# A change to a kernel

A Trainium2 kernel in raw Bass. Each change is traced through the code before it is run; then its result is given, and at the end why.

## The inputs

From the reference program:

~~~python
D_MODEL = 1024
BATCH = 1
SEQ = 1024
DEPTH = 1
DEC_BATCH = 8
DEC_SEQ = 8
PAST_LEN = 2048
PAGE_SIZE = 128
H_ATT = 8
DH_ATT = 64
H_IDX = 8
D_IDX = 64
TOPK_MAX = 256
Q_BLOCK = 128
LRU_W = 512
LRU_BLOCKS = 8
LRU_BS = LRU_W // LRU_BLOCKS
CONV_W = 4
LRU_C = 8.0
H_MEM = 4
DH_MEM = 128
N_MEM = 256
D_FF = 2816
N_BRANCH = 3
EPS = 1e-6
IN_SIZES = (H_ATT * DH_ATT, H_ATT * DH_ATT, H_ATT * DH_ATT, H_IDX * D_IDX, D_IDX, H_IDX,
            LRU_W, LRU_W, H_MEM * DH_MEM, N_BRANCH * D_MODEL)
D_IN = sum(IN_SIZES)
kernel_name = "hybrid_dsa_rglru_memxattn_macaron_step"
~~~

The reference program's inputs, by name, type and shape:

~~~text
x_prompt: float32 [1, 1024, 1024]
x_sample: float32 [8, 8, 1024]
cache_k: float32 [1, 160, 128, 8, 64]
cache_v: float32 [1, 160, 128, 8, 64]
cache_kidx: float32 [1, 160, 128, 64]
page_table: int32 [8, 16]
cache_mem_k: float32 [1, 8, 256, 4, 128]
cache_mem_v: float32 [1, 8, 256, 4, 128]
state_conv: float32 [1, 8, 3, 512]
state_h: float32 [1, 8, 512]
mem_prompt: float32 [1, 256, 1024]
norm_ffn1_g: float32 [1, 1024]
w_ffn1_in: float32 [1, 1024, 5632]
w_ffn1_out: float32 [1, 2816, 1024]
norm_mix_g: float32 [1, 1024]
w_in: float32 [1, 1024, 6728]
q_norm_g: float32 [1, 64]
k_norm_g: float32 [1, 64]
w_attn_o: float32 [1, 512, 1024]
conv_w: float32 [1, 4, 512]
conv_b: float32 [1, 512]
lru_wa: float32 [1, 8, 64, 64]
lru_ba: float32 [1, 512]
lru_wi: float32 [1, 8, 64, 64]
lru_bi: float32 [1, 512]
lru_lambda: float32 [1, 512]
w_lru_o: float32 [1, 512, 1024]
norm_mem_g: float32 [1, 1024]
w_mem_kv: float32 [1, 1024, 1024]
mem_q_norm_g: float32 [1, 128]
mem_k_norm_g: float32 [1, 128]
w_mem_o: float32 [1, 512, 1024]
w_out: float32 [1, 1024, 1024]
norm_ffn2_g: float32 [1, 1024]
w_ffn2_in: float32 [1, 1024, 5632]
w_ffn2_out: float32 [1, 2816, 1024]
~~~

## The kernel

This version passes the check below. Parts that the changes do not touch are left out, as marked.

~~~python
from contextlib import ExitStack, contextmanager
import numpy as np
import concourse.bass as bass
from concourse import mybir
F32 = mybir.dt.float32
F32R = mybir.dt.float32r
BF16 = mybir.dt.bfloat16
I32 = mybir.dt.int32
ALU = mybir.AluOpType
ACT = mybir.ActivationFunctionType
AX = mybir.AxisListType
P = 128
# ... lines 13 to 47 left out
class Memory:
# ... lines 49 to 51 left out
    def at(self, name, shape, dt, offset):
        self.n += 1
        return self.nc.alloc_sbuf_tensor_at(f"{name}_{self.n}", shape, dt, offset=offset)
@contextmanager
def phase(nc):
    given = []
    def sem(name):
        given.append(nc.alloc_semaphore(name=name))
# ... lines 60 to 70 left out
def transposes_pe(pe, nc, jobs, ident, bank, ready, evicted, done):
    for n, job in enumerate(jobs):
# ... lines 73 to 77 left out
        for src in job["src"]:
            rows, cols = src.shape
            mm = pe.transpose(bank[n % len(bank)][0:cols, at:at + rows], src, ident[0:rows, 0:rows])
            at += job.get("step", rows)
        mm.then_inc(done, 1)
def transposes_evict(eng, copy, jobs, which, bank, done, evicted):
    for n, job in enumerate(jobs):
# ... lines 85 to 97 left out
class Operands:
# ... lines 99 to 104 left out
    def __init__(self, sem, mem, bank, bank_t, x, gain, ones, ident, tag, first_bank, small, hi_order=HI_ORDER, lo_order=LO_ORDER):
        self.bank, self.bank_t, self.x, self.gain, self.ones, self.ident = bank, bank_t, x, gain, ones, ident
# ... lines 107 to 109 left out
        for s, (t0, w) in enumerate(HV):
            self.f.append(mem.at(f"op_f{s}{tag}", [P, 2 * OPS, 4, w], F32, AT_H + self.BASE[s]))
            self.r.append(mem.at(f"op_r{s}{tag}", [P, 2 * OPS, 4, w], F32R, AT_H + self.BASE[s]))
# ... lines 113 to 235 left out
class Feed:
# ... lines 237 to 239 left out
    def __init__(self, sem, mem, bank, bank_t, ops, x, raw, w_hi, w_lo, w_in, w_out, tag, start=FIRST, turned=0):
        self.bank, self.bank_t, self.ops, self.x = bank, bank_t, ops, x
# ... lines 242 to 278 left out
    def pairs(self, i):
        return self.few_pairs.get(i, (0, 2, 4, 6))
# ... lines 281 to 400 left out
    def down(self, pe, i, hooks, after=None):
# ... lines 402 to 666 left out
def decoder_step(nc, I, O):
    ctx = ExitStack()
    with ctx:
        mem = Memory(nc)
        bank_t = ctx.enter_context(nc.psum_tensor("bank", [P, 8, 512], F32))
        bank = [bank_t[:, b, :] for b in range(8)]
# ... lines 673 to 697 left out
        with phase(nc) as sem:
# ... lines 699 to 720 left out
            with nc.Block() as block:
                @block.sync
                def _(sp):
# ... lines 724 to 727 left out
                def _(pool):
# ... lines 729 to 733 left out
                def _(pe):
# ... lines 735 to 737 left out
                def _(act):
# ... lines 739 to 742 left out
                def _(dve):
# ... lines 744 to 753 left out
        with phase(nc) as sem:
# ... lines 755 to 777 left out
            with nc.Block() as block:
                @block.sync
                def _(sp):
# ... lines 781 to 786 left out
                def _(pool):
# ... lines 788 to 792 left out
                def _(pe):
# ... lines 794 to 799 left out
                def _(act):
# ... lines 801 to 806 left out
                def _(dve):
# ... lines 808 to 813 left out
def setup_and_feed(nc, sem, mem, bank, feed, x, ident, ones, ones_half, ident16, par, misc, I):
# ... lines 815 to 832 left out
    evicted, late_evicted = sem("evicted"), sem("late_evicted")
    x_rows = I["x_prompt"][0].rearrange("(t p) d -> t p d", p=P)
    s_rows = I["x_sample"].rearrange("b t d -> (b t) d")
    params = [(ROWS[name], n, I[key][0].rearrange(how, c=P) if how else I[key]) for name, n, key, how in (
# ... lines 837 to 842 left out
    jobs = []
    for t, (t0, w) in enumerate(TT):
        for half in range(2):
            jobs.append(dict(
# ... lines 847 to 850 left out
    jobs[0]["needs"].append((made, 3))
    jobs.insert(8, dict(src=[prow[:, :]], dst=par[:, :], psum=lambda b: b[:, 0:N_ROWS],
# ... lines 853 to 856 left out
    def turn(pe, n):
        job = jobs[n]
# ... lines 859 to 868 left out
    def evict(eng, copy, n):
        job = jobs[n]
# ... lines 871 to 883 left out
    def on_sp(sp):
        some_params(sp, 0, len(params))
        for name, key in (("gq", "q_norm_g"), ("gk", "k_norm_g")):
            for half in range(2):
                sp.dma_start(prow[ROWS[name]:ROWS[name] + 1, half * DH:(half + 1) * DH],
                             I[key]).then_inc(rows_loaded, 16)
# ... lines 890 to 1001 left out
def results(nc, sem, mem, bank, feed, x, ident, O):
    early = mem.at("rows_early", [P, D], F32, AT_A + 13312)
    rows = mem.at("rows", [P, 5, D], F32, AT_H)
    turned, evicted = sem("y_turned"), [sem("y_evicted_act"), sem("y_evicted_dve")]
# ... lines 1006 to 1026 left out
    def late_evicted(eng, m):
        if by[m]:
            eng.wait_ge(evicted[1], sum(by[:m + 1]))
        else:
            eng.wait_ge(evicted[0], N0 + m + 1 - sum(by[:m + 1]))
    def late_turn(pe, m):
        for before in range(m - 1, -1, -1):
            if late_bank[before] == late_bank[m]:
                late_evicted(pe, before)
                break
        turn(pe, late_bank[m], *LATE[m])
    def after_down(pe, j):
# ... lines 1039 to 1041 left out
        for m in {5: (0, 1), 6: (2, 3), 7: (4,)}.get(j, ()):
# ... lines 1043 to 1054 left out
    def late_evict(eng, copy, m, me):
        t, half = LATE[m]
        w = TT[t][1]
        if by[m] == me:
            eng.wait_ge(turned, N0 + m + 1)
            copy(rows[0:w, t - 4, half * 512:(half + 1) * 512], bank[late_bank[m]][0:w, :]).then_inc(evicted[me], 1)
# ... lines 1061 to 1081 left out
class NormBehind:
# ... lines 1083 to 1085 left out
        self.bank, self.feed, self.x, self.gain, self.ones, self.hi, self.lo = bank, feed, x, gain, ones, hi, lo
# ... lines 1087 to 1180 left out
    def steps(self, c):
        out = []
        for k in range(KT + 2):
            if k < KT:
                out.append((self.dve_norm, c, k))
            if k >= 2:
                out.append((self.dve_low, c, k - 2))
# ... lines 1188 to 1203 left out
class Indexer:
    def __init__(self):
        self.order = [2, 3, 4, 5, 6, 7, "S"]
        window = {2: (15, 19), 3: (20, 27), 4: (29, 38), 5: (41, 53), 6: (55, 69), 7: (71, 87)}
        self.jobs = []
        self.slots = {}
        self.of_block = {}
        for i in self.order[:-1]:
# ... lines 1212 to 1214 left out
            self.of_block[i] = range(len(self.jobs), len(self.jobs) + len(mine))
            for n, job in enumerate(mine):
                self.slots.setdefault(a + n * (b - a) // len(mine), []).append(len(self.jobs))
                self.jobs.append(job)
# ... lines 1219 to 1226 left out
def mixing_inputs(nc, sem, mem, bank, feed, norm, x, x_kept, h_hi, h_lo, raw, w_hi, w_lo, ident, I, O, scratch, bias, bias_s, rep, misc, column, m_hi, m_lo):
# ... lines 1228 to 1233 left out
    for kind in ("q",) * 4 + ("k",) * 4 + ("qm",) * 4 + ("g",) * 12 + late:
        j = counts.setdefault(kind, 0)
        counts[kind] += 1
        units.append((kind, j, first[kind] + j * P))
    N = len(units)
    staged = [n for n, (kind, _, _) in enumerate(units) if kind in ("q", "k", "qm", "g", "v")]
# ... lines 1240 to 1257 left out
    S = place("S", [P, 2, SEQ], F32, 2 * SEQ * 4)
# ... lines 1259 to 1300 left out
    evicted = sem("mix_evicted")
# ... lines 1302 to 1316 left out
    def dst_of(n):
        kind, j, _ = units[n]
# ... lines 1319 to 1328 left out
    for n in staged:
        s = turn_of[n] % 2
        stores_before.append(counts[s])
# ... lines 1332 to 1360 left out
    def on_sp(sp):
# ... lines 1362 to 1374 left out
        for n in range(N + 2):
# ... lines 1376 to 1414 left out
            if n - 3 in turn_of:
                kind, j, _ = units[n - 3]
# ... lines 1417 to 1499 left out
    def on_pe(pe):
# ... lines 1501 to 1541 left out
        def prompt_dots(m):
            i, h, k0, w = ix.jobs[m]
# ... lines 1544 to 1552 left out
        def turn_v(n):
            j = units[n][1]
            pe.wait_ge(evicted, 3 * (n + 1))
            if j == 0:
                pe.wait_ge(relued, len(ix.jobs))
# ... lines 1558 to 1601 left out
        for q, (n, c) in enumerate(order):
            kind, j, _ = units[n]
# ... lines 1604 to 1640 left out
            for m in ix.slots.get(q, []):
# ... lines 1642 to 1657 left out
    def on_act(act):
# ... lines 1659 to 1678 left out
        def evict(q):
            n, c = order[q]
            kind, j, _ = units[n]
# ... lines 1682 to 1703 left out
            elif kind == "v":
                if j == 0 and c == 0:
                    act.wait_ge(summed, len(ix.jobs))
# ... lines 1707 to 1772 left out
        for q, (n, c) in enumerate(order):
            kind, j, _ = units[n]
# ... lines 1775 to 1814 left out
            for m in ix.slots.get(q, []):
                w2 = ix.jobs[m][3]
# ... lines 1817 to 1820 left out
                i = ix.jobs[m][0]
# ... lines 1822 to 1853 left out
    def on_dve(dve):
# ... lines 1855 to 1972 left out
        LX_DONE = [order.index((n_, 2)) + 1 for n_, (kind, _, _) in enumerate(units) if kind == "lx"]
# ... lines 1974 to 1990 left out
        def add_head(i, m):
            _, h, k0, w = ix.jobs[m]
# ... lines 1993 to 2017 left out
        for at_p, p in enumerate(ix.order):
# ... lines 2019 to 2022 left out
            for r_ in range(rounds):
# ... lines 2024 to 2028 left out
                for f, args in between.get((p, r_), []):
# ... lines 2030 to 2366 left out
    after = dict(keys_normed=(k_normed, 12), first_query=(q_gained, 1),
                 queries_gained=(q_gained, 8), sample_queries=(q_normed, 8), heads_summed=(summed, N),
                 products_done=(ready, 8), mem_values=(copied, 8), mem_rows_copied=(mk_copied, 2),
                 roots_made=(rq_made, 1), even_rows_stored=(stored[0], 64), odd_rows_stored=(stored[1], 64),
                 mem_stored=(out, 32))
# ... lines 2372 to 2374 left out
def attention_plan():
    jobs = []
    for h in range(H):
        jobs += [("att", i, h) for i in (0, 7, 1, 6, 2, 5, 3, 4)] + [("mem", h % 2 * 4 + i, h // 2) for i in range(4)]
# ... lines 2379 to 2388 left out
        [("mpv",), ("ot",)],
        [("mot",)],
        [],
    ]
    plan = []
    turns = 0
    def add(*entry):
        nonlocal turns
        turn = None
        if entry[0] in ("turn", "oturn", "pt", "mpt", "ot", "mot"):
            turn = turns
            turns += 1
        plan.append((entry, turn))
    n = len(jobs)
    add("queries", 0)
    add("keys", 0)
    for s in range(n + 3):
        if s < n:
            add("scores", s)
        if 0 <= s - 3:
            kind, i, h = jobs[s - 3]
            if kind == "att" and i == 4 and h % 2 == 1:
                add("oturn", s - 3, 0)
                add("oturn", s - 3, 1)
            if kind == "mem" and i % 4 == 3:
                add("oturn", s - 3, 0)
        if 0 <= s - 2 < n:
            add("values", s - 2)
        if s >= n - 2:
            add("merge", s - n + 2)
        if 0 <= s - 1 < n:
            kind, i, h = jobs[s - 1]
            blocks = i + 1 if kind == "att" else 2
            for g in range(0, blocks, 4):
                add("turn", s - 1, g, min(4, blocks - g))
        if s < n:
            add("exp", s)
            following = s // 12 + 1
            if s % 12 == 8 and following < H:
                add("keys", following)
            for e in slots[s % 12]:
                add(e[0], s // 12, *e[1:])
            if s % 12 == 7 and following < H:
                add("queries", following)
    return jobs, plan
def attention(nc, sem, mem, bank, bank_t, ident, ident16, qT, kT, qmT, mkT, mv, rq, bias, bias_s, rep, I, O, tail, heads):
    jobs, plan = attention_plan()
    at = AT_X + 8192
    def place(name, shape, dt, size):
        nonlocal at
        t = mem.at(name, shape, dt, at)
        at += (size + 31) // 32 * 32
        assert at <= AT_B - 512, (name, at - AT_B)
        return t
    GP, KG = 4, 3
    UP, GROUPS = PAGES + 2, PAGES // GP
    kt_two = mem.at("kt_two", [P, 2, GP, 4, P], F32, AT_H + 12 * NT * 4)
    v_ring = mem.at("v_ring", [P, UP, 512], F32, AT_W)
    vp = place("vp", [P, 2, 8, P], F32, 8192)
    qq = place("q_stack", [P, SEQ], F32R, 4096)
    kk_hi = place("k_high", [P, SEQ], F32R, 4096)
    kk_lo = place("k_low", [P, SEQ], F32R, 4096)
    kt_third = place("kt_third", [P, GP, 4, P], F32, 12288)
    kt_of = [kt_two[:, 0, :, :, :], kt_two[:, 1, :, :, :], kt_third[:, :, :, :]]
    pb = place("pb", [P, 2, SEQ], F32, 8192)
    pt = place("pt", [P, 8, P], F32, 4096)
    ps = place("ps", [P, PAST + DEC_T], F32, (PAST + DEC_T) * 4)
    pts = place("pts", [P, (PAGES + 1) * NS + 16], F32, ((PAGES + 1) * NS + 16) * 4)
    qbd = place("qbd", [P, DEC_B * NS + 16], F32, 2048 + 64)
    qbd4 = qbd[:, 0:DEC_B * NS].rearrange("p (b j n) -> p b j n", b=DEC_B, j=4)
    qmbd = place("qmbd", [P, DEC_B, 4, 32], F32, 4096)
    o_sb = place("o_sb", [P, 8, P], F32, 4096)
    o_m = place("o_m", [P, 4, P], F32, 2048)
    os_ = place("os", [P, P], F32, P * 4)
    om_ = place("om", [32, 512], F32, 2048)
    vn = place("vn", [DEC_T, 512], F32, 2048)
    mks = place("mks", [P, 4, N_MEM], F32, 4096)
    pm = mem.at("pm", [32, N_MEM], F32, AT_C + 2208)
    ptm = mem.at("ptm", [P, 2, 32], F32, AT_C + 2208 + 1024)
    stats = place("stats", [P, 16], F32, 64)
# ... lines 2469 to 2475 stand in the diff
    k_in = [sem(f"k_in{i}") for i in range(KG)]
    mk_in = sem("mk_in")
    v_in = [sem(f"v_in{i}") for i in range(3)]
    vn_in = sem("vn_in")
    built0, built = sem("qbd_zero"), sem("qbd_built")
    scored, topped, maxed = sem("scored"), sem("topped"), sem("maxed")
    exped, inverted = sem("exped"), sem("inverted")
    valued, normed = sem("valued"), sem("normed")
    turned = sem("turned2")
    evicted = [sem("turn_act"), sem("turn_dve")]
    used5, freed5 = sem("used5"), sem("freed5")
    tail_clear = sem("tail_clear")
    s_max, s_exp, s_inv, s_norm = sem("s_max"), sem("s_exp"), sem("s_inv"), sem("s_norm")
    m_max, m_exp, m_inv, m_norm = sem("m_max"), sem("m_exp"), sem("m_inv"), sem("m_norm")
    turn_of = {entry: turn for entry, turn in plan if turn is not None}
    use_of = {}
    for entry, _ in plan:
        if entry[0] in ("sc", "msc", "pv", "mpv"):
            use_of[entry] = len(use_of)
    last_of = {}
    for s_, job_ in enumerate(jobs):
        last_of[job_[0], job_[2] if job_[0] == "att" else s_ // 12] = s_
    def kept(s):
        what, i, h = jobs[s]
        if what == "att":
            return o_sb[:, i, h % 2 * DH:(h % 2 + 1) * DH]
        return o_m[:, i % 4, :]
    def root(s):
        what, i, h = jobs[s]
        at_h = h if what == "att" else H + h
        return rq[:, i, at_h:at_h + 1]
    def wait_turn(eng, turn):
        eng.wait_ge(evicted[turn % 2], turn // 2 + 1)
    def last_turn(s):
        blocks = jobs[s][1] + 1 if jobs[s][0] == "att" else 2
        g = (blocks - 1) // 4 * 4
        return turn_of[("turn", s, g, blocks - g)]
    def turns_of(s):
        blocks = jobs[s][1] + 1 if jobs[s][0] == "att" else 2
        return [turn_of[("turn", s, g, min(4, blocks - g))] for g in range(0, blocks, 4)]
# ... lines 2516 to 2522 stand in the diff
            _, s, g, w = entry
            if s >= 1:
                eng.wait_ge(valued, s)
            copy(pt[:, g:g + w, :], b[:, 0:w * P].rearrange("p (g n) -> p g n", n=P)).then_inc(evicted[me], 1)
        elif kind == "oturn":
            _, s, g = entry
            what, i, h = jobs[s]
            dst = qT[:, h // 2, g * 512:(g + 1) * 512] if what == "att" else qmT[:, h, (i - 3) * P:(i + 1) * P]
            copy(dst, b).then_inc(evicted[me], 1)
        elif kind == "pt":
            _, b_, g = entry
            if b_ >= 1:
                eng.wait_ge(used5, use_of[("pv", b_ - 1)] + 1)
            if g < 4:
                copy(pts[:, 4 * g * NS:(4 * g + 4) * NS].rearrange("p (g j c) -> p g j c", g=4, j=4),
                     b.rearrange("p (g j c) -> p g j c", g=4, j=4)[:, :, :, 0:16]).then_inc(evicted[me], 1)
            else:
                eng.wait_ge(tail_clear, 1)
                copy(pts[0:DEC_T, PAGES * NS:(PAGES + 1) * NS].rearrange("p (j c) -> p j c", j=4),
                     b[0:DEC_T, 0:P].rearrange("p (j c) -> p j c", j=4)[:, :, 0:16]).then_inc(evicted[me], 1)
        elif kind == "mpt":
            if entry[1] >= 1:
                eng.wait_ge(used5, use_of[("mpv", entry[1] - 1)] + 1)
            copy(ptm[:, :, :], b[:, 0:64].rearrange("p (g n) -> p g n", g=2)).then_inc(evicted[me], 1)
        elif kind == "ot":
            b_ = entry[1]
            for e in range(2):
                r, at = slice(e * DH, (e + 1) * DH), SEQ + 8 * b_
                src = b[r, 0:P].rearrange("p (j c) -> p j c", c=32)[:, :, 8 * e:8 * e + DEC_T]
                ins = copy(qT[r, :, at:at + 8], src)
            ins.then_inc(evicted[me], 1)
        elif kind == "mot":
            b_ = entry[1]
            src = b[:, 0:160].rearrange("p (j c) -> p j c", c=40)[:, :, 0:DEC_T]
            copy(qmT[:, :, SEQ + 8 * b_:SEQ + 8 * b_ + 8], src).then_inc(evicted[me], 1)
    def after_heads(eng, name):
        eng.wait_ge(*heads[name])
    def page(sp, b, u):
        at = b * PAGES + u
        return sp.value_load(table[0:1, at:at + 1], min_val=0, max_val=I["cache_k"].shape[1] - 1)
    def key_pages(sp, b, g, numbers):
        n = GROUPS * b + g
        for u in range(GP):
            sp.dma_start(kt_of[n % KG][:, u, :, :],
                         I["cache_k"][0][bass.ds(numbers[GP * g + u], 1)].rearrange("a p j n -> p (a j) n")
                         ).then_inc(k_in[n % KG], 16)
    first_pages = {}
    def prefetch(sp):
        sp.dma_start(table[:, :], I["page_table"].rearrange("b g -> (b g)").rearrange(
            "(a n) -> a n", a=1)).then_inc(table_in, 16)
        sp.wait_ge(table_in, 16)
        for g in range(KG):
            for u in range(GP * g, GP * (g + 1)):
                first_pages[u] = page(sp, 0, u)
            key_pages(sp, 0, g, first_pages)
    def on_sp(sp):
        v_rows = O["new_v_prompt"][0, 0].rearrange("(t p) h d -> p t (h d)", p=P)
        def values_of(j):
            if j == 0:
                after_heads(sp, "heads_summed")
            if j >= 2:
                sp.wait_ge(valued, last_of["att", 2 * j - 3] + 1)
            sp.dma_start(vp[:, j % 2, :, :], v_rows[:, :, j * P:(j + 1) * P]).then_inc(vp_in[j % 2], 16)
        def keys_of(b, g, pages):
            n = GROUPS * b + g
            if n < KG:
                return
            older = divmod(n - KG, GROUPS)
            sp.wait_ge(used5, use_of[("sc", *older)] + 1)
            for u in range(GP * g, GP * (g + 1)):
                pages[u] = page(sp, b, u)
            key_pages(sp, b, g, pages)
        values_of(0)
        for b in range(DEC_B):
            pages = dict(first_pages) if b == 0 else {}
            if b in (1, 4, 6):
                values_of((b + 1) // 2)
            for g in range(GROUPS - 1):
                keys_of(b, g, pages)
            if b:
                sp.wait_ge(used5, use_of[("msc", b - 1)] + 1)
                sp.dma_start(mks[:, :, :], I["cache_mem_k"][0][b]).then_inc(mk_in, 16)
                sp.wait_ge(used5, use_of[("pv", b - 1)] + 1)
                sp.wait_ge(used5, use_of[("mpv", b - 1)] + 1)
            else:
                after_heads(sp, "products_done")
            for v in range(UP):
                if v < PAGES and v not in pages:
                    pages[v] = page(sp, b, v)
                if v < PAGES:
                    src = I["cache_v"][0][bass.ds(pages[v], 1)].rearrange("a p h d -> p (a h d)")
                else:
                    src = I["cache_mem_v"][0][b].rearrange("(t p) h d -> t p (h d)", p=P)[v - PAGES]
                sp.dma_start(v_ring[:, v, :], src).then_inc(v_in[v // 8], 16)
                if v == 0:
                    if b == 0:
                        after_heads(sp, "even_rows_stored")
                        after_heads(sp, "odd_rows_stored")
                    sp.dma_start(vn[:, :], O["new_v_sample"][0][b].rearrange("t h d -> t (h d)")
                                 ).then_inc(vn_in, 16)
            if b == 0:
                after_heads(sp, "mem_stored")
                sp.dma_start(mks[:, :, :], I["cache_mem_k"][0][b]).then_inc(mk_in, 16)
            keys_of(b, GROUPS - 1, pages)
    def on_pool(pool):
        after_heads(pool, "sample_queries")
        pool.memset(qbd[:, :], 0.0).then_inc(built0, 1)
        pool.memset(qmbd[:, :, :, :], 0.0).then_inc(built0, 1)
        pool.wait_ge(built0, 2)
        for j in range(4):
            for e in range(2):
                h = 2 * j + e
                r = slice(e * DH, (e + 1) * DH)
                if h:
                    pool.wait_ge(built, h)
                pool.tensor_copy(qbd4[r, :, j, e * 8:e * 8 + 8],
                                 qT[r, j, SEQ:NT].rearrange("p (b t) -> p b t", b=DEC_B)).then_inc(built, 1)
        pool.wait_ge(built, H)
        for h in range(H_MEM):
            pool.tensor_copy(qmbd[:, :, h, h * 8:h * 8 + 8],
                             qmT[:, h, SEQ:NT].rearrange("p (b t) -> p b t", b=DEC_B)).then_inc(built, 1)
    def on_pe(pe):
        after_heads(pe, "mem_rows_copied")
        after_heads(pe, "sample_queries")
        for entry, turn in plan:
# ... lines 2648 to 2658 stand in the diff
                if s >= 2:
                    pe.wait_ge(exped, s - 1)
                if what == "mem":
                    if s == 8:
                        after_heads(pe, "queries_gained")
                    mm = pe.matmul(bank[b0][:, 0:N_MEM], qmT[:, h, i * P:(i + 1) * P], mkT[:, h, :],
                                   start=True, stop=True)
                else:
                    keys = (i + 1) * P
                    if i == 0:
                        pe.wait_ge(k_low, 2 * (h + 1))
                        pe.wait_ge(q_low, h + 1)
                    for c, k0 in enumerate(range(0, keys, 512)):
                        w = min(512, keys - k0)
                        out = bank[b0 + c][:, 0:w]
                        pe.matmul(out, qq[:, i * P:(i + 1) * P], kk_hi[:, k0:k0 + w], start=True, stop=False)
                        pe.matmul(out, qq[:, i * P:(i + 1) * P], kk_lo[:, k0:k0 + w], start=False, stop=False)
                        mm = pe.matmul(out, ident16[:, :], bias[:, bias_at(i) + k0:bias_at(i) + k0 + w], start=False,
                                       stop=True)
                mm.then_inc(scored, 1)
            elif kind == "turn":
                _, s, g, w = entry
                pe.wait_ge(exped, s + 1)
                for q in range(w):
                    mm = pe.transpose(tb[:, q * P:(q + 1) * P], pb[:, s % 2, (g + q) * P:(g + q + 1) * P],
                                      ident[:, :])
                mm.then_inc(turned, 1)
            elif kind == "values":
                what, i, h = jobs[s]
                for t in turns_of(s):
                    wait_turn(pe, t)
                if what == "att" and i == 0:
                    pe.wait_ge(vp_in[h // 2 % 2], 16 * (h // 4 + 1))
                if s >= 1:
                    pe.wait_ge(normed, s)
                if what == "att":
                    for j in range(i + 1):
                        mm = pe.matmul(bank[6][:, 0:DH], pt[:, j, :], vp[:, h // 2 % 2, j, h % 2 * DH:(h % 2 + 1) * DH],
                                       start=(j == 0), stop=(j == i))
                else:
                    for j in range(2):
                        mm = pe.matmul(bank[6][:, 0:P], pt[:, j, :], mv[:, j, h * P:(h + 1) * P],
                                       start=(j == 0), stop=(j == 1))
                mm.then_inc(valued, 1)
            elif kind == "oturn":
                pe.wait_ge(normed, s + 1)
                o = o_sb[:, 4 * entry[2]:4 * entry[2] + 4, :] if jobs[s][0] == "att" else o_m
                for q in range(4):
                    mm = pe.transpose(tb[:, q * P:(q + 1) * P], o[:, q, :], ident[:, :])
                mm.then_inc(turned, 1)
            elif kind == "sc":
                _, b, g = entry
                if use_of[entry]:
                    pe.wait_ge(freed5, use_of[entry])
                if b == 0 and g == 0:
                    pe.wait_ge(built, 12)
                w = 512 if g < 4 else DEC_T
                if g < GROUPS:
                    n = GROUPS * b + g
                    pe.wait_ge(k_in[n % KG], 16 * GP * (n // KG + 1))
                for j in range(4):
                    a = b * NS + 16 * j
                    pe.matmul(bank[5][32 * j:32 * j + 32, 0:w], rep[:, a:a + 32],
                              bias_s[:, g * 512:g * 512 + w], start=True, stop=False, tile_position=(0, 32 * j))
                for j in range(4):
                    a = (4 * b + j) * 16
                    to = bank[5][32 * j:32 * j + 32, 0:w]
                    if g < GROUPS:
                        keys = kt_of[n % KG][:, :, j, :]
                        to = to.rearrange("p (u n) -> p u n", u=GP)
                    else:
                        keys = kT[:, j, SEQ + 8 * b:SEQ + 8 * b + 8]
                    mm = pe.matmul(to, qbd[:, a:a + 32], keys, start=False, stop=True, tile_position=(0, 32 * j))
                mm.then_inc(used5, 1)
            elif kind == "msc":
                pe.wait_ge(freed5, use_of[entry])
                pe.wait_ge(mk_in, 16 * (s + 1))
                for h in range(H_MEM):
                    mm = pe.matmul(bank[5][0:32, 0:N_MEM], qmbd[:, s, h, :], mks[:, h, :], start=(h == 0),
                                   stop=(h == 3))
                mm.then_inc(used5, 1)
            elif kind == "pt":
                pe.wait_ge(s_exp, s + 1)
                g = entry[2]
                if g < 4:
                    for q in range(4):
                        k = 4 * g + q
                        mm = pe.transpose(tb[:, q * P:(q + 1) * P], ps[:, k * P:(k + 1) * P], ident[:, :])
                else:
                    mm = pe.transpose(tb[0:DEC_T, 0:P], ps[:, PAST:PAST + DEC_T], ident[:, :])
                mm.then_inc(turned, 1)
            elif kind == "pv":
                pe.wait_ge(freed5, use_of[entry])
# ... lines 2752 to 2766 left out
            elif kind == "ot":
                pe.wait_ge(s_norm, s + 1)
                pe.transpose(tb[:, 0:P], os_[:, :], ident[:, :]).then_inc(turned, 1)
            elif kind == "mpt":
                pe.wait_ge(m_exp, s + 1)
                for j in range(2):
                    mm = pe.transpose(tb[:, j * 32:(j + 1) * 32], pm[:, j * P:(j + 1) * P], ident[0:32, 0:32])
                mm.then_inc(turned, 1)
            elif kind == "mpv":
                pe.wait_ge(freed5, use_of[entry])
# ... lines 2777 to 2782 left out
            elif kind == "mot":
                pe.wait_ge(m_norm, s + 1)
                for j in range(4):
                    mm = pe.transpose(tb[:, j * 32:(j + 1) * 32], om_[:, j * P:(j + 1) * P], ident[0:32, 0:32])
# ... lines 2787 to 2790 left out
    def queries_high(act, h):
        j, rows, _ = halves(h)
# ... lines 2793 to 2806 left out
    def on_act(act):
        for entry, turn in plan:
            kind, s = entry[0], entry[1]
# ... lines 2810 to 2815 left out
            evict(act, act.copy, 0, entry, turn)
            if kind == "exp":
                what, i, h = jobs[s]
# ... lines 2819 to 2828 left out
            elif kind == "sc":
                _, b, g = entry
                w = 512 if g < 4 else DEC_T
                act.wait_ge(used5, use_of[entry] + 1)
# ... lines 2833 to 2848 left out
    def on_dve(dve):
        def stack_low(h):
            j, rows, other = halves(h)
            dve.wait_ge(q_high, h + 1)
            dve.tensor_tensor(qq[other, :], qT[rows, j, 0:SEQ], qq[rows, :].bitcast(F32),
                              ALU.subtract).then_inc(q_low, 1)
            dve.wait_ge(k_high, 2 * h + 1)
            dve.tensor_tensor(kk_lo[rows, :], kT[rows, j, 0:SEQ], kk_hi[rows, :].bitcast(F32),
                              ALU.subtract).then_inc(k_low, 1)
            dve.wait_ge(k_high, 2 * h + 2)
            dve.tensor_tensor(kk_lo[other, :], kT[rows, j, 0:SEQ], kk_hi[rows, :].bitcast(F32),
                              ALU.subtract).then_inc(k_low, 1)
        for entry, turn in plan:
            kind, s = entry[0], entry[1]
            if kind == "merge":
                tail.dve(dve, s)
            if kind == "keys":
                stack_low(s)
                if s == 0:
                    dve.memset(pts[:, PAGES * NS:(PAGES + 1) * NS + 16], 0.0).then_inc(tail_clear, 1)
            evict(dve, dve.tensor_copy, 1, entry, turn)
            if kind == "scores":
                what, i, h = jobs[s]
                b0 = 2 * (s % 2)
                keys = (i + 1) * P if what == "att" else N_MEM
                dve.wait_ge(scored, s + 1)
                if s >= 4:
                    dve.wait_ge(exped, s - 3)
                dve.tensor_reduce(top[:, s % 4:s % 4 + 1], bank_t[:, b0:b0 + 2, :].rearrange(
                    "p b n -> p (b n)")[:, 0:keys], AX.X, ALU.max, negate=True).then_inc(topped, 1)
                dve.wait_ge(topped, s + 1)
                dve.tensor_tensor(nm[:, s % 4:s % 4 + 1], top[:, s % 4:s % 4 + 1], root(s),
                                  ALU.mult).then_inc(maxed, 1)
            elif kind == "values":
                what, i, h = jobs[s]
                w = DH if what == "att" else P
                dve.wait_ge(exped, s + 1)
                dve.reciprocal(rinv[:, s % 4:s % 4 + 1], rsum[:, s % 4:s % 4 + 1]).then_inc(inverted, 1)
                dve.wait_ge(valued, s + 1)
                dve.wait_ge(inverted, s + 1)
                if what == "att" and h >= 2 and h % 2 == 0 and i == 0:
                    dve.wait_ge(turned, turn_of[("oturn", last_of["att", h - 1], 1)] + 1)
                if what == "mem" and i % 4 == 0 and s >= 12:
                    dve.wait_ge(turned, turn_of[("oturn", last_of["mem", s // 12 - 1], 0)] + 1)
                if s == 0:
                    after_heads(dve, "even_rows_stored")
                    after_heads(dve, "odd_rows_stored")
                dve.tensor_scalar(kept(s), bank[6][:, 0:w], rinv[:, s % 4:s % 4 + 1], None, ALU.mult
                                  ).then_inc(normed, 1)
            elif kind == "smax":
                dve.wait_ge(freed5, use_of[("sc", s, 4)] + 1)
                if s >= 1:
                    dve.wait_ge(s_exp, s)
                dve.tensor_reduce(st[:, 0:1], ps[:, :], AX.X, ALU.max, negate=True).then_inc(s_max, 1)
            elif kind == "msc":
                dve.wait_ge(used5, use_of[entry] + 1)
                dve.tensor_reduce(st[0:32, 3:4], bank[5][0:32, 0:N_MEM], AX.X, ALU.max,
                                  negate=True).then_inc(m_max, 1)
            elif kind == "pv":
                dve.wait_ge(s_exp, s + 1)
                dve.reciprocal(st[:, 2:3], st[:, 1:2]).then_inc(s_inv, 1)
                dve.wait_ge(s_inv, s + 1)
                dve.wait_ge(used5, use_of[entry] + 1)
                if s >= 1:
                    dve.wait_ge(turned, turn_of[("ot", s - 1)] + 1)
                dve.tensor_scalar(os_[:, :], bank[5][:, 0:P], st[:, 2:3], None, ALU.mult).then_inc(s_norm, 1)
                dve.wait_ge(s_norm, s + 1)
                dve.sem_inc(freed5, 1)
            elif kind == "mpv":
                dve.wait_ge(m_exp, s + 1)
                dve.reciprocal(st[0:32, 5:6], st[0:32, 4:5]).then_inc(m_inv, 1)
                dve.wait_ge(m_inv, s + 1)
                dve.wait_ge(used5, use_of[entry] + 1)
                if s >= 1:
                    dve.wait_ge(turned, turn_of[("mot", s - 1)] + 1)
                dve.tensor_scalar(om_[:, :], bank[5][0:32, :], st[0:32, 5:6], None, ALU.mult).then_inc(m_norm, 1)
                dve.wait_ge(m_norm, s + 1)
                dve.sem_inc(freed5, 1)
    n_turns = sum(turn is not None for _, turn in plan)
    tail.bind(dict(
        keys_scored=(scored, last_of["att", H - 1] + 1),
        pages_used=(used5, use_of[("sc", DEC_B - 1, GROUPS)] + 1),
# ... lines 2931 to 2936 stand in the diff
def merge(nc, sem, mem, bank, feed, x, raw, w_hi, w_lo, qT, qmT, x_kept, I, scratch):
    FOUR = 4 * NT * 4
    LATE = AT_X + 8192 + 45056
    o_hi = [mem.at(f"mo_hi{br}", [P, 4, NT], F32R, at) for br, at in enumerate((AT_H + 3 * FOUR, AT_A, AT_H))]
    o_lo = [mem.at(f"mo_lo{br}", [P, 4, NT], F32R, at) for br, at in enumerate((LATE, LATE + FOUR, AT_H + FOUR))]
    oy = mem.at("oy", [P, 4, NT], F32, AT_X + 16384)
    gate = mem.at("gate", [P, 2, NT], F32, LATE + 2 * FOUR)
    gated = mem.at("gated", [P, 2, CW], F32, LATE + 2 * FOUR + 2 * NT * 4)
    m = mem.at("m", [P, KT, NT], F32, AT_X)
    m_hi = mem.at("m_hi2", [P, KT, NT], F32R, AT_A)
    m_lo = mem.at("m_lo2", [P, KT, NT], F32R, AT_H + 2 * FOUR)
    x2 = mem.at("x2", [P, 4, 576], F32, AT_A + 2 * FOUR)
    WIDE = [(0, 512), (512, 288), (800, 288)]
    sq = [mem.at(f"mg_sq{c}", [P, w], F32, AT_A + at) for c, ((_, w), at) in enumerate(zip(WIDE, (62976, 65024, 66176)))]
    branches = [("w_lru_o", oy), ("w_attn_o", qT), ("w_mem_o", qmT)]
    gate_of = [1, 0, 2]
    order = [1, 3, 5, 0, 2, 4]
    of_attention = {}
    def after_attention(eng, name):
        eng.wait_ge(*of_attention[name])
    loaded = [sem(f"mg_loaded{i}") for i in range(3)]
    high, low, ready = sem("mg_high"), sem("mg_low"), sem("mg_ready")
    y_in, gate_in = sem("y_in"), [sem("gate_in0"), sem("gate_in1")]
    o_high, o_low = sem("o_high"), sem("o_low")
    taken, added = sem("mg_taken"), sem("mg_added")
    m_high, m_low, done = sem("m_high"), sem("m_low"), sem("wo_done")
    x_in = [sem(f"x_in{i}") for i in range(4)]
    w_out = I["w_out"][0].rearrange("(k p) n -> p k n", p=P)
    N1, N2 = 12, 2 * KT
    N = N1 + N2
    ITEMS = 6 * N1
    def ready_after(n):
        return 6 * (n + 1) if n < N1 else ITEMS + last_of[n - N1] + 1
    ops = feed.ops
    squared, added_squares, summed = sem("mg_squared"), sem("mg_added_squares"), sem("mg_summed")
    SPREAD = 6
    ss = [mem.at(f"mg_ss{s}", [P, 2 * w], F32, AT_A + at) for s, ((_, w), at) in enumerate(zip(HV, (56064, 44032)))]
    outs = [(j, 0) for j in range(KT)] + [(j, c) for j in range(KT) for c in (1, 2)]
    unit_of = [j + (KT if c else 0) for j, c in outs]
    last_of = [max(i for i, u_ in enumerate(unit_of) if u_ == u) for u in range(N2)]
    def on_sp(sp):
        def gates(n):
            br, u = divmod(n, 4)
            for half in range(2):
                g = 2 * n + half
                if g >= 2:
                    sp.wait_ge(taken, 3 * (g - 1))
                sp.dma_start(gate[:, g % 2, :], scratch["g"][gate_of[br] * KT + 2 * u + half]
                             ).then_inc(gate_in[g % 2], 16)
        after_attention(sp, "keys_scored")
        after_attention(sp, "pages_used")
        sp.dma_start(oy[:, :, :], scratch["y"].rearrange("j p n -> p j n")).then_inc(y_in, 16)
        gates(0)
        after_attention(sp, "values_used")
        for n in range(N):
            if n >= 3:
                sp.wait_ge(low, n - 2)
            if n >= N1:
                u = n - N1
                late, j = divmod(u, KT)
                sp.dma_start(raw[:, n % 3, :].rearrange("p (k c) -> p k c", k=KT),
                             w_out[:, :, j * P:(j + 1) * P]).then_inc(loaded[n % 3], 16)
                if u == 0:
                    gates(n - 1)
                    sp.wait_ge(ready, ready_after(7))
                if u >= 4:
                    sp.wait_ge(done, last_of[u - 4] + 1)
                t0, w = HV[late]
                sp.dma_start(x2[:, u % 4, 0:2 * w], x_kept[:, j, t0:t0 + 2 * w]).then_inc(x_in[u % 4], 16)
                continue
            br, u = divmod(n, 4)
            w = I[branches[br][0]][0].rearrange("(k p) n -> p k n", p=P)
            sp.dma_start(raw[:, n % 3, :].rearrange("p (k c) -> p k c", k=4),
                         w[:, :, u * 256:(u + 1) * 256]).then_inc(loaded[n % 3], 16)
            if n >= 2:
                gates(n - 1)
        sp.wait_ge(low, N)
    def between(sp, i, u):
        if i == 0 and u == 3:
            sp.wait_ge(done, len(outs))
        elif i == 0 and u == 4:
            sp.wait_ge(summed, 2)
        elif i == 0 and u == 5:
            sp.wait_ge(ready, ITEMS + len(outs))
    def on_pool(pool):
        for n in range(N):
            pool.wait_ge(high, n + 1)
            pool.tensor_tensor(w_lo[:, n % 3, :], raw[:, n % 3, :], w_hi[:, n % 3, :].bitcast(F32),
                               ALU.subtract).then_inc(low, 1)
        for m_ in (S1, S2, S3, S4):
            feed.combine(pool, 0, m_)
    def branch_product(pe, q):
        n, half, c = q // 6, q // 3 % 2, q % 3
        br, u = divmod(n, 4)
# ... lines 3031 to 3036 stand in the diff
            pe.wait_ge(taken, q - 5)
        for k in range(4):
            if u == 0 and half == 0 and c == 0:
                pe.wait_ge(o_low, 4 * br + k + 1)
            mm = products(pe, bank[order[q % 6]][:, 0:w],
                          lambda k: w_hi[:, n % 3, k * 256 + half * P:k * 256 + half * P + P],
                          lambda k: w_lo[:, n % 3, k * 256 + half * P:k * 256 + half * P + P],
                          lambda k: o_hi[br][:, k, t0:t0 + w], lambda k: o_lo[br][:, k, t0:t0 + w],
                          [(k, k)], k == 0, k == 3)
        mm.then_inc(ready, 1)
    def on_pe(pe):
        for q in range(EARLY_PRODUCTS, ITEMS):
            branch_product(pe, q)
        for i, (j, c) in enumerate(outs):
            n = N1 + unit_of[i]
            q = ITEMS + i
            t0, w = WIDE[c]
            if c < 2:
                pe.wait_ge(low, n + 1)
            if i < 6:
                pe.wait_ge(taken, q - 5)
            else:
                pe.wait_ge(done, i - 5)
            for k in range(KT):
                if j == 0:
                    pe.wait_ge(m_low, 3 * k + (2, 3, 3)[c])
                mm = products(pe, bank[order[q % 6]][:, 0:w], lambda k: w_hi[:, n % 3, k * P:(k + 1) * P],
                              lambda k: w_lo[:, n % 3, k * P:(k + 1) * P], lambda k: m_hi[:, k, t0:t0 + w],
                              lambda k: m_lo[:, k, t0:t0 + w], [(k, k)], k == 0, k == KT - 1)
            mm.then_inc(ready, 1)
            if i == KT + 2:
                sum_squares(pe, 0, KT)
            elif i == KT + 5:
                ops.pe_spread(pe, 0)
    def sum_squares(pe, s, values):
        pe.wait_ge(added_squares, values)
        if s:
            pe.wait_ge(ops.rooted, 1)
        for t in range(*ops.TILES[s]):
            a, n = TT[t]
            a -= HV[s][0]
            mm = pe.matmul(bank[7][0:n, t:t + 1], ss[s][:, a:a + n], ops.ones[:, 0:1], start=True, stop=True)
        mm.then_inc(summed, 1)
    def high_part(act, n):
        act.wait_ge(loaded[n % 3], 16 * (n // 3 + 1))
        if n >= 3:
            act.wait_ge(ready, ready_after(n - 3))
        act.copy(w_hi[:, n % 3, :], raw[:, n % 3, :]).then_inc(high, 1)
    def square(act, i):
        j, c = outs[i]
        t0, w = WIDE[c]
        act.wait_ge(done, i + 1)
        if j:
            act.wait_ge(added_squares, outs.index((j - 1, c)) + 1)
        act.activation(sq[c][:, :], x[:, j, t0:t0 + w], ACT.Square).then_inc(squared, 1)
    def split_high(act, br, k):
        act.copy(o_hi[br][:, k, :], branches[br][1][:, k, :]).then_inc(o_high, 1)
    def on_act(act):
        def split(br):
            if br == 1:
                after_attention(act, "valued")
                after_attention(act, "dve_evicted")
            else:
                act.wait_ge(o_low, 8)
            for k in range(4):
                split_high(act, br, k)
        def merged_high(n):
            for half in range(2):
                for c, (t0, w) in enumerate(CH):
                    k = 2 * (n - 8) + half
                    act.wait_ge(added, 24 + 3 * k + c + 1)
                    if n == 8 and half == 0 and c == 0:
                        act.wait_ge(ready, ready_after(7))
                    act.copy(m_hi[:, k, t0:t0 + w], m[:, k, t0:t0 + w]).then_inc(m_high, 1)
        high_part(act, 1)
        for n in range(N):
            br, u = divmod(n, 4)
            if u == 1 and br < 2:
                split(br + 1)
            if n + 2 < N:
# ... lines 3117 to 3174 left out
    def on_dve(dve):
        def split(br):
            if br == 1:
                after_attention(dve, "turned")
# ... lines 3179 to 3292 left out
def kernel(**inputs):
# ... lines 3294 to 3301 left out
    I = {name: nc.dram_tensor(f"in_{name}", a.shape, mybir.dt.from_np(a.dtype), kind="ExternalInput").ap()
         for name, a in arrays.items()}
# ... lines 3304 to 3306 left out
    return tuple(r.results[0][f"out_{name}"] for name, _ in OUTS)
~~~

## The check

Each version is built for the chip and then run in the instruction-level simulator with its race detector on. The run must end, and the outputs must be finite and agree with the reference within bounds. A version can fail by a data race, a semaphore race, a deadlock, NaN or inf, wrong values, a read of memory that it has not written, or a refusal by the build. The simulator fills memory that was never written with NaN and refuses most reads of bytes that still belong to an earlier tile.

## Change 1, to the kernel above

~~~diff
--- before.py
+++ after.py
@@ -2469,7 +2469,15 @@
     nm, rsum, rinv, top = stats[:, 0:4], stats[:, 4:8], stats[:, 8:12], stats[:, 12:16]
     st = mem.at("st", [P, 8], F32, AT_C + 3552)
     table = mem.at("table2", [1, DEC_B * PAGES], I32, AT_C + 3584)
-    turn_bank = [bank[4], bank[7]]
+    last_third = max(turn for entry, turn in plan if turn is not None and entry[0] == "turn" and entry[1] < len(jobs) - 6)
+    bank_of, before = [], []
+    held = {}
+    for turn in range(sum(turn is not None for _, turn in plan)):
+        free = (4, 7, 1) if turn <= last_third else (4, 7)
+        b_ = min(free, key=lambda b: held.get(b, -1))
+        bank_of.append(b_)
+        before.append(held.get(b_))
+        held[b_] = turn
     table_in = sem("table_in")
     vp_in = [sem("vp_in0"), sem("vp_in1")]
     q_high, q_low, k_high, k_low = sem("stack_q_high"), sem("stack_q_low"), sem("stack_k_high"), sem("stack_k_low")
@@ -2516,7 +2524,7 @@
     def evict(eng, copy, me, entry, turn):
         if turn is None or turn % 2 != me:
             return
-        b = turn_bank[me]
+        b = bank[bank_of[turn]]
         eng.wait_ge(turned, turn + 1)
         kind = entry[0]
         if kind == "turn":
@@ -2648,11 +2656,11 @@
             kind, s = entry[0], entry[1]
             if kind == "merge":
                 tail.pe(pe, s)
-            if turn is not None and turn >= 2:
-                wait_turn(pe, turn - 2)
+            if turn is not None and before[turn] is not None:
+                wait_turn(pe, before[turn])
             if turn == 1 or kind == "values" and s == 0:
                 after_heads(pe, "mem_values")
-            tb = turn_bank[turn % 2] if turn is not None else None
+            tb = bank[bank_of[turn]] if turn is not None else None
             if kind == "scores":
                 what, i, h = jobs[s]
                 b0 = 2 * (s % 2)
@@ -2931,6 +2939,7 @@
         values_used=(used5, use_of[("mpv", DEC_B - 1)] + 1),
         values_freed=(freed5, use_of[("mpv", DEC_B - 1)] + 1),
         before_last_exped=(exped, len(jobs) - 1), exped=(exped, len(jobs)), valued=(valued, len(jobs)),
+        third_evicted=(evicted[last_third % 2], last_third // 2 + 1),
         turned=(turned, n_turns), act_evicted=(evicted[0], (n_turns + 1) // 2), dve_evicted=(evicted[1], n_turns // 2)))
     return on_sp, on_pool, on_pe, on_act, on_dve, prefetch, first_stack
 EARLY_PRODUCTS = 2
@@ -3031,6 +3040,10 @@
         t0, w = CH[c]
         if half == 0 and c == 0:
             pe.wait_ge(low, n + 1)
+        if q == 0:
+            after_attention(pe, "third_evicted")
+        if q == 5:
+            after_attention(pe, "dve_evicted")
         if q in (2, 3, 4, 5):
             after_attention(pe, ("values_freed", "before_last_exped", "exped", "act_evicted")[q - 2])
         if q >= 6:
~~~

### Trace

1. The diff, hunk by hunk.
 - Hunk 1: `turn_bank = [bank[4], bank[7]]` becomes lists `bank_of` and `before`, filled for every turn. PSUM bank 1 joins banks 4 and 7 for turns up to `last_third`.
 - Hunk 2: `evict` reads `bank[bank_of[turn]]` in place of `turn_bank[me]`.
 - Hunk 3: PE waits for `before[turn]` in place of `turn - 2`, and `tb` comes from `bank_of`.
 - Hunk 4: `tail.bind` gets `third_evicted` on `evicted[last_third % 2]`.
 - Hunk 5: `branch_product` waits on `third_evicted` at q 0 and on `dve_evicted` at q 5.

2. Assignment by hand. `held` starts empty, so `min` returns 4 for turn 0, 7 for turn 1, 1 for turn 2, all with `before` None. Turn 3 gets 4 (before 0), turn 4 gets 7 (before 1), turn 5 gets 1 (before 2). Up to `last_third` = L the rotation has period 3. After L there are three cases. L on bank 1: L+1 takes 4 (before L-2), L+2 takes 7 (before L-1). L on 4: L+1 takes 7 (before L-2), L+2 takes 4 (before L). L on 7: L+1 takes 4 (before L-1), L+2 takes 7 (before L). From L+3 on, `before` is turn-2. No wait is stricter than the old turn-2, so these waits add no cycle.

3. Does any score product still use bank 1? `b0 = 2 * (s % 2)` and `out = bank[b0 + c]` with c = 1 only when keys exceed 512. A head gives twelve jobs: i = 0, 7, 1, 6, 2, 5, 3, 4, then four mem jobs. Twelve is even, so parity repeats for every head. Even s carries i = 0, 1, 2, 3 (at most 512 keys) or mem (256 keys): bank 0 only. Odd s carries i = 7, 6, 5, 4 (1024 to 640 keys): banks 2 and 3. For s = 0, 6 and 90 the widths are 128, 512 and 512. The DVE reduction takes `bank_t[:, b0:b0 + 2, :]` but cuts it to `[:, 0:keys]`, which stays inside bank 0 for even s. The printed products of `sc` and `msc` go to bank 5, `values` to bank 6, and the DVE reads of `pv` and `mpv` name bank 5. Bank 1 is idle during the heads. The ACT exp read is left out; summing past `keys` would already be meaningless.

4. Does eviction still name the right engine? `evict` keeps `turn % 2 != me`, so parity picks ACT or DVE, while the bank no longer follows parity. `wait_turn(pe, before[turn])` waits on `evicted[before % 2]` at `before // 2 + 1`, the engine that really evicted that turn. Turn 3 on bank 4 waits ACT ≥ 1; turn 6 waits DVE ≥ 2; turn 5 on bank 1 waits ACT ≥ 2. Each semaphore has one incrementing engine, and turns of one parity go in plan order, so the counts mean what the formula says. The evictor itself waits `turned >= turn + 1`. Two evictions of bank 4 by different engines are therefore separated by the PE transpose between them; the bank is never touched by two engines at once.

5. Bank 1's first use: turn 2. Could an eviction from the mixing phase still be reading it? The plan reaches `values` 0, then the two turns of job 1, at loop s = 2. `scores` 2 has waited `exped` 1, `values` 0 or turn 1 has waited `mem_values`, and the turn of job 1 waits `exped` 2. Attention's DVE reductions follow `scored`, and ACT's exponentials stand after its mixing work. The Trainium skill's PSUM page says ScalarE and VectorE queues are strict FIFO, so their earlier bank reads stand ahead of these signals. The mixing code's own bank list is left out; nothing printed shows a later reader of bank 1.

6. With PE allowed one more turn in flight, does an SBUF tile lose a guard? `pt` is written by `evict` only after `valued >= s`, and `values` waits every turn in `turns_of(s)` by name. `pts` and `ptm` wait `used5` of the previous `pv` or `mpv`. `os_` and `om_` rewrites wait `turned` of the `ot` or `mot` concerned. `o_sb` and `o_m` rewrites wait `turned` of the `oturn`. All of these name their turn or use directly rather than leaning on turn-2. The waits of `pv` and `mpv` on PE before their products are left out.

7. Handover to the merge. `order = [1, 3, 5, 0, 2, 4]`, so q 0 writes bank 1 and q 5 writes bank 4; bank 7 belongs to `sum_squares`. With 96 jobs, L is the last `turn` entry of s < 90: job 89, i = 5, six blocks, group g = 4, added at loop s = 90. Suspicion: `third_evicted` watches only L's parity, while the last turn on bank 1 may be L-1, of the other engine. The first `merge` entry is at s = 94. By then the turns of jobs 90, 91 (two) and 92 have been issued, at least L+1 to L+4. `values` 91 has waited both turns of job 91, which are adjacent `turn` entries in one inner loop and so of opposite parity, both above L. That puts ACT and DVE past every turn up to L. The other parity is covered as well.

8. Bank 4 at q 5: its last turn may now be odd. `act_evicted` already stands in the tuple at q 5, and the added `dve_evicted` (n_turns // 2) covers the odd ones. Both totals are reachable: all evictions belong to attention's ACT and DVE programs, and q 5 lies past `EARLY_PRODUCTS = 2`, after the last transpose. Bank 7 in `sum_squares` comes much later on the same PE queue, behind both waits.

9. Could q 0's new wait hang? L's eviction precedes any `merge` entry in both evictors' plan order, and its transpose precedes on PE. `third_evicted` is in the dictionary passed to `tail.bind`, alongside `act_evicted`, which is looked up in the same way.

10. Legality: transposes write up to `tb[:, 0:512]`, one fp32 bank, in bank 1 as in 4 and 7. Names `held`, `before` and `bank_of` collide with nothing printed in `attention`; `b_` is local again inside `evict`. No SBUF is added.

11. Weighing: the riskiest new access is the early product q 0 writing bank 1 after transposes evicted by either engine; the waits in `values` 91 together with `third_evicted` close it. The residual doubt is the unprinted last mixing reader of bank 1. The forecast is a pass.

Verdict before the run: it passes the check (chance of passing: 83 in 100).

### Result

The version passed the check.

## Why change 1 passed

A near version failed with a data race:

~~~text
PsumBankConflict: PSUM bank conflict (core 0): PE WRITE(bank) and the earlier DVE READ(bank) both use PSUM bank 4, partitions 0-31, and nothing orders them: the earlier instruction is DVE instruction #2437 and engine PE is only synchronized with DVE instructions through #2436.
Prior Instruction I-42673 : DVE TensorCopy wait:S[turned2]>=208 out=[dt.float32@qmT_97_22424_set+3776:[[4352, 128], [1, 512]]] in=[dt.float32@bank_set+2048:[[4096, 128], [1, 512]]]  update:S[turn_dve]++1
[cut]
~~~

From that version to this one:

~~~diff
--- before.py
+++ after.py
@@ -2940,4 +2940,5 @@
         values_freed=(freed5, use_of[("mpv", DEC_B - 1)] + 1),
         before_last_exped=(exped, len(jobs) - 1), exped=(exped, len(jobs)), valued=(valued, len(jobs)),
+        third_evicted=(evicted[last_third % 2], last_third // 2 + 1),
         turned=(turned, n_turns), act_evicted=(evicted[0], (n_turns + 1) // 2), dve_evicted=(evicted[1], n_turns // 2)))
     return on_sp, on_pool, on_pe, on_act, on_dve, prefetch, first_stack
@@ -3040,4 +3041,8 @@
         if half == 0 and c == 0:
             pe.wait_ge(low, n + 1)
+        if q == 0:
+            after_attention(pe, "third_evicted")
+        if q == 5:
+            after_attention(pe, "dve_evicted")
         if q in (2, 3, 4, 5):
             after_attention(pe, ("values_freed", "before_last_exped", "exped", "act_evicted")[q - 2])
~~~

Bank 1 is idle in the heads: even `scores` jobs have at most 512 keys and fill bank 0, while odd ones use banks 2 and 3. The place most easily broken is the handover to the merge. A turn's bank no longer follows `turn % 2`, but its evicting engine does, so an odd turn, read by DVE, can sit in bank 4.

`order = [1, 3, 5, 0, 2, 4]` makes q 5 write bank 4, and the tuple already gives it `act_evicted`, which covers even turns only. The added `after_attention(pe, "dve_evicted")` at q 5 covers the odd ones.

The near version lacks that line. Its message shows a DVE TensorCopy waiting `turned2` >= 208, so turn 207, reading bank 4 into `qmT` (an `oturn` copy) and raising `turn_dve`. PE is synchronized one DVE instruction short. The cut message does not name the PE write, but this copy is the plan's last turn (offset 3776 in `qmT` is head 3 from column 512, so job 95), and q 5 is the first printed product on bank 4 after it.

The rule is the message's: two engines on one PSUM bank and partitions must be ordered. The PSUM skill page says the same by bank and quadrant.

For q 0 on bank 1, the waits of `values` 91 on both turns of job 91 already put both evictors past `last_third`; `third_evicted` repeats this for its own parity. A version with `dve_evicted` alone was not run.

On a chip. No chip run of this version is shown, and a pass in the simulator leaves that open.

The trace in hindsight. Step 8 decided it: bank 4's last turn may be odd, and `dve_evicted` at q 5 covers it. Step 11 ranked bank 1 at q 0 as riskiest, but the near run broke on bank 4.

Step 3 is false in "Odd s carries i = 7, 6, 5, 4 (1024 to 640 keys)": odd s also carries mem jobs, at positions 9 and 11 of each twelve, with 256 keys in bank 2. Bank 1 stays free.

Step 5 rested on the left-out slot lists for turn 2's place in the plan and on the left-out mixing code. Steps 7 to 9 rested on the unprinted tail for where the early products are issued.

The pass settles, in the simulator, the doubt about a last mixing reader of bank 1.

To carry over. When PSUM banks are reassigned so that a bank no longer belongs to one evicting engine, check that the next phase's first write to each such bank waits for every engine that may have read it last.
